# Two conditioned layers: Hyena, differential attention, gated feed-forward, spatial gating unit

A Trainium2 kernel in Tile, and a series of changes to it. Each change is traced through the code, then its result is given.

The kernel runs a front part with filters, transforms and projections, then attention, and then one list of `Step` objects that `run` traces in order, each with a use and, where needed, a load and a preparation. Large products use a seven-product block scheme (`M1` to `M7`), and in the list each operand is split by `hilo` into a high and a low half, so that `mm3` issues three matmuls into one PSUM bank. Weights, most split operands and intermediate blocks live in 40 slots of tag `u`, the residual stream in eight slots of tag `x`, and matmul results in eight banks. Side work such as `norm`, `mods1` and `gated` is written as generators that `Later.tick` advances after each step. Tile derives all semaphores from the traced reads and writes, so the order of the trace fixes which value each instruction sees.

## The inputs

The reference program's inputs, by name, type and shape:

~~~text
x: float32 [1, 1024, 1024]
c: float32 [1, 1024]
ctx: float32 [1, 256, 1024]
c_ctx: float32 [1024]
mod_w: float32 [2, 1024, 6144]
mod_b: float32 [2, 6144]
norm_mix_g: float32 [2, 1024]
norm_ffn_g: float32 [2, 1024]
ffn_w_up: float32 [2, 1024, 5632]
ffn_conv_w: float32 [2, 3, 5632]
ffn_conv_b: float32 [2, 5632]
ffn_w_down: float32 [2, 2816, 1024]
ab_w_in: float32 [1, 1024, 3072]
hy_conv_w: float32 [1, 3, 1536]
hy_conv_b: float32 [1, 1536]
hy_w1: float32 [1, 33, 64]
hy_b1: float32 [1, 64]
hy_freq: float32 [1, 2, 64]
hy_w2: float32 [1, 64, 64]
hy_b2: float32 [1, 64]
hy_w3: float32 [1, 64, 2048]
hy_bias: float32 [1, 2, 512]
da_lambda: float32 [1, 4, 64]
da_subln_g: float32 [1, 128]
ab_w_out: float32 [1, 1024, 1024]
sgu_w_in: float32 [1, 1024, 2048]
sgu_b_in: float32 [1, 2048]
sgu_ln_g: float32 [1, 1024]
sgu_ln_b: float32 [1, 1024]
sgu_w_s: float32 [1, 8, 128, 128]
sgu_b_s: float32 [1, 8, 128]
sgu_w_out: float32 [1, 1024, 1024]
final_norm_g: float32 [1024]
~~~

## The kernel

This version passes the check below. Parts that the changes do not touch are left out, as marked.

~~~python
import math
from contextlib import ExitStack
import numpy as np
import concourse.bass as bass
import concourse.tile as tile
from concourse import mybir
from concourse._compat import with_exitstack
from concourse.masks import make_identity
F32 = mybir.dt.float32
F32R = mybir.dt.float32r
AF = mybir.ActivationFunctionType
ALU = mybir.AluOpType
AX = mybir.AxisListType
PSUM = bass.MemoryType.PSUM
DRAM = bass.MemoryType.DRAM
MUL, ADD, SUB = ALU.mult, ALU.add, ALU.subtract
P = 128
D = 1024
S = 1024
CTX = 256
NK = D // P
FF = 2816
NF = FF // P
HEADS = 4
NKEY = S + CTX
CH = 256
DH = 64
F8, T4 = 7, 4
NU, EARLY, LATE, AHEAD, DAHEAD, MIXWAIT = 40, 3, 0, 3, 5, 1
N0, N1 = 6, 0
PP = 30
PB, LAG = 8, 3
NM, M0, M1, M2, MP, MV = 3, 4, 4, 3, 2, tuple(range(8))
SIDE = 27
OAHEAD = 1
MD, MY = 45, 3
SQM = "GGGVVVV"
E_W, E_D, E_O = "VGGVGGG", "GVGV", "GGVV"
E_M, E_11, E_21, E_S, E_2, E_3, E_4, E_5 = "VGVGVGVV", "VVGV", "GGGG", "VVVV", "VGGV", "VVVV", "VVVV", "VVVV"
PO = "wtap"
T3P = 1
SQ = 5
OG, OM5, OM3 = (0,), 5, 8
INP = (1,)
SF, SA, SU = "left", "right", "left"
FIRST = 4000
STQ = lambda nc: nc.scalar.dma_start
RT2 = math.sqrt(0.5)
EPS = 1e-6
COLS = [("c", 8), ("cctx", 8), ("nmix0", 8), ("nffn0", 8), ("nmix1", 8), ("nffn1", 8), ("fin", 8),
        ("modb0", 48), ("modb1", 48),
        ("fw00", 44), ("fw01", 44), ("fw02", 44), ("fb0", 44),
        ("fw10", 44), ("fw11", 44), ("fw12", 44), ("fb1", 44),
# ... lines 54 to 56 left out
CO, NCOL = {}, 0
# ... lines 58 to 60 left out
TWO_PI = 2.0 * math.pi
MAGIC = 12582912.0
HALF_TURN = 0.49999997
@with_exitstack
def tile_kernel(ctx: ExitStack, tc: tile.TileContext, ap: dict, out: bass.AP, stop=None):
    nc = tc.nc
    V, A, G, T = nc.vector, nc.scalar, nc.gpsimd, nc.tensor
# ... lines 68 to 70 left out
    def nm(s):
        uid[0] += 1
        return f"{s}_{uid[0]}"
    cpool = ctx.enter_context(tc.tile_pool(name="cpool", bufs=1))
    dram = ctx.enter_context(tc.tile_pool(name="dram", bufs=1, space=DRAM))
    def ctile(shape, dt, n):
        return cpool.tile(shape, dt, tag=n, name=n)
    cols = ctile([P, NCOL], F32, "cols")
    ld(cols, ap["cols"])
    def col(name, i=0):
        return cols[:, CO[name] + i : CO[name] + i + 1]
    def colr(name, a, b):
        return cols[:, CO[name] + a : CO[name] + b]
    ident = ctile([P, P], F32, "ident")
# ... lines 85 to 89 left out
    def stt(eng, o, a, sc, b, op0, op1):
        eng.scalar_tensor_tensor(out=o, in0=a, scalar=sc, in1=b, op0=op0, op1=op1)
    def binop(op):
        def f(eng, o, a, b):
            eng.tensor_tensor(out=o, in0=a, in1=b, op=op)
        return f
    add, sub, mul = binop(ADD), binop(SUB), binop(MUL)
    def split(hi, lo, x, ehi=None, elo=None):
        ehi, elo = ehi or A, elo or V
        if ehi is A:
            A.copy(out=hi, in_=x)
        else:
            ehi.tensor_scalar(out=hi, in0=x, scalar1=1.0, scalar2=0.0, op0=MUL, op1=ADD)
        sub(elo, lo, x, hi)
    def mm(o, l, r, st, sp):
        T.matmul(o, l, r, start=st, stop=sp)
    def mm3(o, lh, ll, rh, rl, st=True, sp=True):
        mm(o, lh, rh, st, False)
        mm(o, lh, rl, False, False)
        mm(o, ll, rh, False, sp)
# ... lines 110 to 141 left out
    def raw_unit(src):
        r = W.pool.tile([P, 1024], F32, tag=W.tag, name=nm("wraw"))
        ld(r.rearrange("p (k n) -> p k n", k=2) if len(src.shape) == 3 else r, src)
        return r
    def first():
        return tc.high_priority(FIRST)
    def wunit(src, elo=None):
        r = raw_unit(src)
        h = W.pool.tile([P, 1024], F32R, tag="whi", name=nm("whi"))
        l = W.pool.tile([P, 1024], F32R, tag="wlo", name=nm("wlo"))
        with first():
            split(h, l, r, A, elo or G)
        return h, l
    def mtile(ps, w, hhi, hlo, n=S):
        for c0 in range(0, n, 512):
            c = slice(c0, min(n, c0 + 512))
            for k in range(NK):
                kk = slice(k * P, (k + 1) * P)
                mm3(ps[:, c], w[0][:, kk], w[1][:, kk], hhi[k][:, c], hlo[k][:, c], k == 0, k == NK - 1)
# ... lines 161 to 163 left out
    A.activation(siluc, cols[:, 0:16], AF.Silu)
    def mod_acc(srcs, acc):
        for k in range(NK):
            r = raw_unit(srcs[k])
            sc = siluc[:, k : k + 1]
            if k == 0:
                A.activation(acc, r, AF.Copy, scale=sc)
            else:
                stt(V, acc, r, sc, acc, MUL, ADD)
            yield
    def mod_cols(ps, dst, acc, bias):
        for j in range(8):
            mm(ps[:, j : j + 1], acc[:, j * P : (j + 1) * P], ones[:, 0:1], True, True)
        add(V, dst, ps[:, 0:8], bias)
    def fold(name, gain, sc):
        t = ctile([P, 8], F32, name)
        stt(V, t, sc, 1.0, gain, ADD, MUL)
        return t
    def rstd_bcast(acc, n, scale, tp, newps, dg):
# ... lines 183 to 186 left out
        v = tp.tile([P, 8], F32, tag="sv", name=nm("sv"), bufs=2)
        V.tensor_scalar(out=v[:, :nt], in0=ps[:, :nt], scalar1=scale, scalar2=EPS, op0=MUL, op1=ADD)
        r = tp.tile([P, 8], F32, tag="sr", name=nm("sr"), bufs=2)
        G.tensor_tensor(out=r[:, :nt], in0=v[:, :nt], in1=mhalf[:, :nt], op=ALU.pow)
        R = newps()
        bcast(R, r, nt, dg)
        return R
    def bcast(R, r, nt, dg):
        for j in range(nt):
            V.tensor_scalar(out=dg[:, j * P : (j + 1) * P], in0=ident, scalar1=r[:, j : j + 1],
                            scalar2=None, op0=MUL)
        for c in range(0, nt * P, 512):
            w = min(512, nt * P - c)
            mm(R[:, c : c + w], ones, dg[:, c : c + w], True, True)
# ... lines 201 to 209 left out
    BLOCKS = ("B11", "B21", "B22", "T1", "T2", "T3", "T4")
    BOF = {"M1": "B11", "M2": "B21", "M3": "B22", "M4": "T4", "M5": "T1", "M6": "T2", "M7": "T3"}
    H0, H1 = slice(0, 512), slice(512, 1024)
    HALF = (H0, H1)
    WHERE = {"M1": [(0,), (1,)], "M2": [(0, 0)], "M6": [(0, 1), (1,)], "M7": [(1,)], "M4": [(1, 0)],
             "M5": [(1, 1), (0, 1)], "M3": [(0, 1)]}
    Hd = dram.tile([2, 2, 2, P, 2048], F32, name="Hd")
    x1d = dram.tile([2, P, 8, CH], F32, name="x1d")
    x2d = dram.tile([4, P, S], F32, name="x2d")
    yd = dram.tile([NK, P, S], F32, name="yd")
    Qd = dram.tile([HEADS, 2, P, S], F32, name="Qd")
    Kd = dram.tile([HEADS, 2, P, NKEY], F32, name="Kd")
    Vd = dram.tile([P, 10, 512], F32, name="Vd")
    lam_init = 0.8 - 0.6 * math.exp(0.0)
    nlam, sg = ctile([P, 1], F32, "nlam"), ctile([P, 1], F32, "sg")
    def r32(x):
        return x.bitcast(F32)
    def gated_sum(x, gate):
        def accum(m, j, p):
            for i, *l in WHERE[m]:
                n, q = 4 * i + j, p
                if l:
                    y = x[n][:, HALF[l[0]]]
                else:
                    y, q = x[n].rearrange("p (a n) -> p a n", a=2), p[:, None, :].to_broadcast([P, 2, 512])
                stt(V, y, q, gate[:, n : n + 1], y, MUL, ADD)
        return accum
    def layer0_front(fp):
        with ExitStack() as es:
            h8pool = es.enter_context(tc.tile_pool(name="h8", side=SA, reuse_waits="tile", bufs=2))
            tp = es.enter_context(tc.tile_pool(name="tmp0", side=SA, reuse_waits="tile", bufs=2))
            W.pool = es.enter_context(tc.tile_pool(name="w0", side=SA, reuse_waits="tile", bufs=2))
            hpool = es.enter_context(tc.tile_pool(name="h0", side=SA, reuse_waits="tile", bufs=1))
            pf = es.enter_context(tc.tile_pool(name="pf", reuse_waits="tile", bufs=2, space=PSUM))
            pj = es.enter_context(tc.tile_pool(name="pj", reuse_waits="tile", bufs=2, space=PSUM))
            def ps2(tag="pj"):
                return (pf if tag == "pf" else pj).tile([P, 1024], F32, tag=tag, name=nm(tag))
            def ps4():
                return ps2("pf").rearrange("p (r n) -> p r n", r=4)
            def t4(dt=F32):
                return tp.tile([P, S], dt, tag="t4", name=nm("t4"), bufs=T4)
            def f8(dt=F32):
                return fp.tile([P, 2, 4, CH], dt, tag="f8", name=nm("f8"))
            def f8z(dt=F32):
                return f8(dt).rearrange("p a b n -> p (a b) n")
            def h8(src, shape):
                t = h8pool.tile([P, 2048], F32, tag="h8", name=nm("h8"))
                st(t, src)
                return t.rearrange("p (a b c) -> p a b c", a=shape[0], b=shape[1])
            tbf = hpool.tile([P, 2, 8, P], F32, tag="tbf", name="tbf")
            tbi = hpool.tile([P, 2, 8, P], F32, tag="tbi", name="tbi")
            h2s = hpool.tile([P, S], F32R, tag="h2s", name="h2s")
            def filter_mlp():
                w1 = tp.tile([P, 64], F32, tag="fw1", name="fw1", bufs=1)
                w2 = tp.tile([P, 64], F32, tag="fw2", name="fw2", bufs=1)
# ... lines 265 to 269 left out
                ft = tp.tile([P, 2], F32, tag="ft", name="ft", bufs=1)
# ... lines 271 to 295 left out
            for k in range(NK):
                x = hpool.tile([P, S], F32, tag=f"hl{k}", name=f"x{k}")
# ... lines 298 to 300 left out
            for i in range(2):
                for k in range(NK):
                    r = hpool.tile([P, S], F32, tag=f"hh{k}", name=nm("mw"))
# ... lines 304 to 316 left out
            R = rstd_bcast(acc, S, 1.0 / D, tp, lambda: ps2("pf"), t4())
# ... lines 318 to 323 left out
            R = rstd_bcast(sq[:, 0], CTX, 1.0 / D, tp, lambda: ps2("pf"), sq[:, 1])
# ... lines 325 to 341 left out
            for k in range(NK):
                t = t4()
                V.tensor_scalar(out=t, in0=xk[k], scalar1=Ax[:, k : k + 1], scalar2=mods[0][:, k : k + 1], op0=MUL, op1=ADD)
                h = hpool.tile([P, S], F32R, tag=f"hh{k}", name=f"hh{k}")
                l = hpool.tile([P, S], F32R, tag=f"hl{k}", name=f"hl{k}")
# ... lines 347 to 353 left out
            def fwd(z, c, g, rs=range(4)):
                ps = ps4()
                for r in rs:
                    mm(ps[:, r], tbf[:, c, g * 4 + r], z[:, g * 4 + r], True, True)
                return ps
# ... lines 359 to 395 left out
            def dft_part(z, w):
# ... lines 397 to 413 left out
                X = f8()
# ... lines 415 to 428 left out
            def filters():
                h2r = h2s.rearrange("p (s r) -> p r s", r=8)
                for o in range(2):
# ... lines 432 to 445 left out
                    for half in range(2):
                        win = h8(ap["window"][half], (1, 8))[:, 0]
                        cs = slice(half * CH, (half + 1) * CH)
                        dsk = tp.tile([P, CH], F32, tag="dsk", name=nm("dsk"), bufs=1)
                        ld(dsk[0:1], ap["dskip"][o : o + 1, cs])
                        for sd in range(2):
# ... lines 452 to 459 left out
                            if sd == 0:
# ... lines 461 to 463 left out
                                f0 = tp.tile([P, CH], F32, tag="f0", name=nm("f0"), bufs=1)
# ... lines 465 to 469 left out
                            X = yield from dft_part(z, sd)
# ... lines 471 to 475 left out
            def spectrum(X, o, half):
                for par in range(2):
                    x = X[par]
                    H = h8(Hd[o, half, par], (2, 4))
# ... lines 480 to 487 left out
            def idft(Y):
# ... lines 489 to 493 left out
                E = ye
# ... lines 495 to 504 left out
                O = yo
# ... lines 506 to 527 left out
            def conv_chain(half):
# ... lines 529 to 531 left out
                for o in range(2):
                    X = yield from dft(z)
# ... lines 534 to 585 left out
            def to_time(a):
                ps = ps2()
                av = a.rearrange("p (s r) -> p r s", r=8)
                for r in range(8):
                    T.transpose(ps[:, r * P : (r + 1) * P], av[:, r], ident)
                return ps.rearrange("p (r c) -> p r c", r=8)
# ... lines 592 to 656 left out
            def proj_qk():
# ... lines 658 to 661 left out
                for h in range(HEADS):
                    for kind, dst in ((1, Kd), (0, Qd)):
# ... lines 664 to 668 left out
                        if late:
                            t = h8pool.tile([P, 2, S], F32R, tag="h8", name=nm("h8"))
# ... lines 671 to 684 left out
            def main():
                for gen in (proj_v(), proj_kc(), proj_hyena(), proj_qk()):
                    yield from gen
            def side():
                yield from filters()
                ld(tbi, ap["dfti"])
                for half in range(2):
                    yield from conv_chain(half)
                done.add("side")
            eager(main(), side())
    def attention(fp, x):
        with ExitStack() as es:
            def pool(name, bufs):
                return es.enter_context(tc.tile_pool(name=name, side=SA, reuse_waits="tile", bufs=bufs))
            ps_ = {c: pool(*{"t": ("att", 2), "w": ("wa", MP + 1), "a": ("at", 2), "p": ("p", PB)}[c]) for c in PO}
            tp, W.pool, ap_, pp = (ps_[c] for c in "twap")
            pools = {n: es.enter_context(tc.tile_pool(name=n, reuse_waits="tile", bufs=1, space=PSUM))
                     for n in ("s0", "tr", "s1", "pv")}
            def f8(dt):
                return fp.tile([P, 2048], dt, tag="f8", name=nm("f8"))
            def bank(tag="tr"):
                return pools[tag].tile([P, 512], F32, tag=tag, name=nm(tag))
            def scores_bank(m):
                return pools[f"s{m}"].tile([P, NKEY], F32, tag="s", name=nm("s"))
            def mods0():
                units = [(i, k) for i in range(NM) for k in range(NK)]
                raw = []
                for n, (i, k) in enumerate(units):
# ... lines 713 to 717 left out
                    if k == 0:
                        acc = tp.tile([P, 1024], F32, tag="macc", name=nm("macc"), bufs=1)
# ... lines 720 to 729 left out
            def load_head(h):
                if h % 2:
                    k = [tp.tile([P, NKEY], F32R, tag="k", name=nm("k"), bufs=4) for _ in range(4)]
                    q = [tp.tile([P, S], F32R, tag="q", name=nm("q"), bufs=2) for _ in range(2)]
                    v = tp.tile([P, 10, P], F32, tag="v", name=nm("v"), bufs=1)
# ... lines 735 to 747 left out
            def scores(q, m):
                q.s = scores_bank(m)
                for c in (slice(0, 512), slice(512, 1024), slice(1024, NKEY)):
                    mm(q.s[:, c], q.Q[m][:, q.qs], q.K[2 * m][:, c], True, False)
                    mm(q.s[:, c], q.Q[m][:, q.qs], q.K[2 * m + 1][:, c], False, True)
            def maximum(q):
                q.nx = sm.tile([P, 1], F32, tag="nx", name=nm("nx"), bufs=4)
                V.reduce_max(out=q.nx, in_=q.s, axis=AX.X, negate=True)
            def exponent(q, m):
                q.p.append(pp.tile([P, NKEY], F32, tag="p", name=nm("p"), bufs=PB))
                A.activation(q.p[m], q.s, AF.Exp, bias=q.nx, accum_out=q.l[:, m : m + 1])
            def factors(q):
                ri = sm.tile([P, 2], F32, tag="ri", name=nm("ri"), bufs=3)
                V.reciprocal(ri, q.l)
                V.tensor_copy(q.g.r0[:, q.j : q.j + 1], ri[:, 0:1])
                q.f = sm.tile([P, 1], F32, tag="f", name=nm("f"), bufs=3)
                stt(V, q.f, q.l[:, 0:1], ri[:, 1:2], nlam, MUL, MUL)
            def difference(q, e):
                A.activation(q.p[1], q.p[1], AF.Copy, scale=q.f)
                add(e, q.p[0], q.p[0], q.p[1])
            def transposes(q, i):
                k0, n = 4 * i, min(4, 10 - 4 * i)
                q.t = bank()
                for k in range(n):
                    T.transpose(q.t[:, k * P : (k + 1) * P], q.p[0][:, (k0 + k) * P : (k0 + k + 1) * P], ident)
# ... lines 773 to 788 left out
            def headnorm(g):
                sq, t, r0 = aux[:, 0], sm.tile([P, 4], F32, tag="rt", name=nm("rt")), g.r0
# ... lines 791 to 801 left out
                F = bank()
# ... lines 803 to 806 left out
            def two_rows(src, k, n=2):
                r = spare.pop(0) if spare else W.pool.tile([P, 2, 512], F32, tag="wraw", name=nm("wraw"))
                ld(r[:, :n], src[k : k + n].rearrange("k p n -> p k n"))
                return r
            def parts(name, tag):
                if tag == "p":
                    t = [pp.tile([P, NKEY], F32R, tag="p", name=nm("p"), bufs=PB) for _ in range(4)]
# ... lines 814 to 817 left out
                return hi, lo
            def operand(name, src):
                hi, lo = parts(name, "f8")
                raw = []
# ... lines 822 to 829 left out
            def operand3(name, a, b, c, op, tag, last=None):
                hi, lo = parts(name, tag)
                for k in (0, 2):
                    x, y, z = two_rows(a, k, 2 if k == 0 or last is None else 1), two_rows(b, k), two_rows(c, k)
                    yield
                    for i in range(2):
                        xi = x[:, i] if k + i < 3 or last is None else last
                        yi = y[:, i]
                        op(V, yi, xi, yi)
                        (sub if op is add else add)(V, yi, yi, z[:, i])
                        A.copy(out=hi[k + i], in_=yi)
                        sub(G, lo[k + i], yi, hi[k + i])
                        yield
            def stream():
                for i in range(NK):
                    x.append(ua.tile([P, S], F32, tag="x", name=nm("x")))
                    ld(x[i], ap["xT"][i])
                yield
            def operands():
                yield from operand("w1", ap["wabo"][0:4][:, :, H0])
                yield from operand("w2", ap["wabo"][4:8][:, :, H0])
                yield from operand("b1", yd[0:4][:, :, H0])
                wo = ap["wabo"]
                yield from operand3("w6", wo[0:4][:, :, H1], wo[4:8][:, :, H1], wo[0:4][:, :, H0], add, "p")
            def product(m):
                (wh, wl), (bh, bl) = wb["w" + m[1]], wb["b" + m[1]]
                accum = gated_sum(x, mods[0][:, 16:24])
                ps = [scores_bank(j // 2)[:, :1024] if j % 2 == 0 else None for j in range(4)]
                ps = [ps[j // 2 * 2][:, HALF[j % 2]] for j in range(4)]
                order = [(k, j) for j in range(4) for k in range(4)] if m != "M6" else [(k, j) for k in range(4) for j in range(4)]
                for n, (k, j) in enumerate(order):
                    js = slice(j * P, (j + 1) * P)
                    mm3(ps[j], wh[k][:, js], wl[k][:, js], bh[k], bl[k], k == 0, k == 3)
                    if k == 3:
                        accum(m, j, ps[j])
                    if n % 4 == 3:
                        yield
            class Obj:
                pass
            def heads():
# ... lines 870 to 889 left out
                def nrm():
                    if norms and next(norms[0], 1):
                        norms.pop(0)
                side, fill = operands(), iter(())
                for i in range(32 + LAG):
# ... lines 895 to 897 left out
                    if q:
                        if q.j == 0:
                            q.g.v = kqv[q.g.h][2]
                            q.g.r0 = sm.tile([P, 4], F32, tag="r0", name=nm("r0"), bufs=3)
                        q.K, q.Q, _ = kqv[q.g.h]
                        q.p, q.l = [], sm.tile([P, 2], F32, tag="l2", name=nm("l2"), bufs=3)
                        scores(q, 0)
                    if t:
                        if t.j % 2 == 0:
                            at = ap_.tile([P, 10, 2 * P], F32, tag="at", name=nm("at"))
# ... lines 908 to 975 left out
    sm = ctx.enter_context(tc.tile_pool(name="sm", reuse_waits="tile", bufs=2))
    x1 = []
    with tc.tile_pool(name="f0", side=SF, reuse_waits="tile", bufs=F8) as fp:
# ... lines 979 to 981 left out
        ua = ctx.enter_context(tc.tile_pool(name="x", side=SA, reuse_waits="tile", bufs=NK))
# ... lines 983 to 985 left out
    up = ctx.enter_context(tc.tile_pool(name="u", side=SU, reuse_waits="tile", bufs=NU))
    W.pool, W.tag = up, "u"
    sp = ctx.enter_context(tc.tile_pool(name="small", side=SU, reuse_waits="tile", bufs=2))
    pb = ctx.enter_context(tc.tile_pool(name="pb", reuse_waits="tile", bufs=8, space=PSUM))
    def xunit(dt=F32):
        return ua.tile([P, S], dt, tag="x", name=nm("x"))
    def unit(dt=F32):
        return up.tile([P, S], dt, tag="u", name=nm("u"))
    def bank():
        return pb.tile([P, 512], F32, tag="b", name=nm("b"))
    lo_turn = [0]
    def E(s, i):
        return V if s[i] == "V" else G
    def hilo(x, elo=None, new=unit):
        t = new(F32R)
        A.copy(out=t[:, H0], in_=x)
        sub(elo or G, t[:, H1], x, t[:, H0])
        return t[:, H0], t[:, H1]
    class Step:
        def __init__(self, use, prep=None, load=None, ahead=8, prep_ahead=None):
            self.use, self.prep, self.load, self.ahead, self.prep_ahead = use, prep, load, ahead, prep_ahead or AHEAD
    class Later:
        gens = []
        @classmethod
        def add(cls, gen, wait=0):
            cls.gens.append([gen, wait])
        @classmethod
        def tick(cls):
            for g in list(cls.gens):
# ... lines 1015 to 1020 left out
                else:
                    g[1] -= 1
    def run(steps):
        n = len(steps)
        loaded = prepped = 0
        for i, s in enumerate(steps):
            while loaded < n and loaded <= i + steps[loaded].ahead:
                if steps[loaded].load:
                    steps[loaded].load()
                loaded += 1
            while prepped < n and prepped <= i + steps[prepped].prep_ahead and prepped < loaded:
                if steps[prepped].prep:
                    with tc.high_priority(PP):
                        steps[prepped].prep()
                prepped += 1
            s.use()
            Later.tick()
        while Later.gens:
            Later.tick()
    class Stream:
        T = None
    class Squares:
        def __init__(self, acc):
            self.terms, self.n = [acc], 0
        def add(self, x):
            self.n += 1
            if self.n == 1:
                A.activation(self.terms[0], x, AF.Square)
                return
            sq = sp.tile([P, 512], F32, tag="sq", name=nm("sq"), bufs=4)
            A.activation(sq, x, AF.Square)
            e = SQM[self.n - 2]
            if e == "t":
                self.terms.append(sq)
            elif e == "a":
                add(V, self.terms[-1], self.terms[-1], sq)
            else:
                add(V if e == "V" else G, self.terms[0], self.terms[0], sq)
    def rstd(sqs, box):
        ps, terms = bank(), sqs.terms
        for j in range(4):
            for i, t in enumerate(terms):
                mm(ps[:, j : j + 1], t[:, j * P : (j + 1) * P], ones[:, 0:1], i == 0, i == len(terms) - 1)
        v = sp.tile([P, 4], F32, tag="sv", name=nm("sv"))
        V.tensor_scalar(out=v, in0=ps[:, 0:4], scalar1=1.0 / D, scalar2=EPS, op0=MUL, op1=ADD)
        G.tensor_tensor(out=v, in0=v, in1=mhalf[:, 0:4], op=ALU.pow)
        t = unit()
        for j in range(4):
            V.tensor_scalar(out=t[:, j * P : (j + 1) * P], in0=ident, scalar1=v[:, j : j + 1], scalar2=None, op0=MUL)
        yield 1
        R = bank()
        mm(R, ones, t[:, H0], True, True)
        A.copy(out=t[:, H1], in_=R)
        box.append(t[:, H1])
        yield N1
    def norm(x, sqs, l, a, b):
# ... lines 1077 to 1081 left out
        T = Stream.T
        def block(n, k, src, e):
            T[n][k] = hilo(src, e)
        for k in range(4):
            for i in (k, k + 4):
                mul(E(E_M, i), x[i][:, c], x[i][:, c], R)
                A.activation(x[i][:, c], x[i][:, c], AF.Identity, bias=b[:, i : i + 1], scale=a[:, i : i + 1])
            if l == 0:
                block("B11", k, x[k][:, H0], E(E_11, k))
                block("B21", k, x[k + 4][:, H0], E(E_21, k))
                yield 1
        if l == 0:
            return
        t3 = [unit(), unit()]
        t3 = [t3[k // 2][:, HALF[k % 2]] for k in range(4)]
        for k in range(4):
            y, z, e = x[k], x[k + 4], E(E_S, k)
            sub(e, t3[k], z[:, H1], y[:, H1])
            sub(e, y[:, H1], y[:, H1], y[:, H0])
            sub(e, y[:, H0], z[:, H1], y[:, H1])
            block("T2", k, y[:, H0], E(E_2, k))
            yield k % 2
        for k in range(4):
            block("T3", k, t3[k], E(E_3, k))
            yield k % 2
        for k in range(4):
            y, z = x[k], x[k + 4]
            sub(G if k % 2 else V, z[:, H0], z[:, H0], y[:, H0])
            block("T4", k, z[:, H0], E(E_4, k))
            yield k % 2
        for n, i in (("T1", 0), ("B22", 4)):
            for k in range(4):
                T[n][k] = hilo(x[i + k][:, H1], E(E_5, k), unit if i + k == 0 else xunit)
                yield k % 2
    def wsums(a11, a21, a12, a22):
        s2 = unit()[:, H0]
        sub(V, a11, a11, a21)
        sub(V, s2, a22, a11)
        add(V, a21, a21, a22)
        sub(V, a12, a12, s2)
        return s2
    def up_steps(src1, src2, post, ahead=8):
        st_ = {}
        def load(m):
            w = unit()
            ld(w, src1 if m == "M1" else src2)
            if m == "M1":
                st_["w1"], st_["q"] = w, {"M1": w[:, H0], "M2": w[:, H1]}
            else:
                st_["w2"] = w
        def prep(m):
            q = st_["q"]
            if m == "M6":
                w1, w2 = st_.pop("w1"), st_.pop("w2")
                s2 = wsums(w1[:, H0], w2[:, H0], w1[:, H1], w2[:, H1])
                q.update({"M4": w2[:, H1], "M7": w1[:, H0], "M6": s2, "M5": w2[:, H0], "M3": w1[:, H1]})
            st_[m] = hilo(q.pop(m), E(E_W, int(m[1]) - 1))
        def use(m):
            ps = bank()
            wh, wl = st_.pop(m)
            for k in range(4):
                kk = slice(k * P, (k + 1) * P)
                mm3(ps, wh[:, kk], wl[:, kk], *Stream.T[BOF[m]][k], k == 0, k == 3)
            if m == "M1":
                c1 = st_["c1"] = unit()
                A.copy(out=c1.rearrange("p (a n) -> p a n", a=2), in_=ps[:, None, :].to_broadcast([P, 2, 512]))
                return
            c1 = st_["c1"]
            if m == "M7":
                st_["c2"] = unit()
            c2 = st_.get("c2")
            for o, x in {"M2": [(c1, H0)], "M6": [(c1, H1)], "M4": [(c2, H0)], "M5": [(c2, H1), (c1, H1)],
                         "M3": [(c1, H1)], "M7": [(c2, H1)]}[m]:
                src = {"M7": c1, "M4": c2}.get(m, o)[:, x if m != "M4" else H1]
                add(V, o[:, x], src, ps)
            if m == "M3":
                post(c1, c2)
        return {m: Step(lambda m=m: use(m), lambda m=m: prep(m), (lambda m=m: load(m)) if m in ("M1", "M6") else None, ahead)
                for m in ORDER}
    ORDER = ("M1", "M2", "M6", "M7", "M4", "M5", "M3")
    def up_phase(pairs, post, early=0, late=0):
        ss = [up_steps(s1, s2, lambda c1, c2, i=i: post(i, c1, c2)) for i, s1, s2 in pairs]
        out = []
        for m in ORDER:
            out += [s[m] for s in ss[:early]]
        late = min(late, len(ss) - early)
        for s in ss[early : len(ss) - late]:
            out += [s[m] for m in ORDER]
        for m in ORDER:
            out += [s[m] for s in ss[len(ss) - late :]]
        return out
    def down_steps(nk, wsrc, bload, bprep, accum, done, x=None, resident=False, ahead=4, products=ORDER, prep_ahead=lambda m: None):
        w, bs, banks = {}, {}, {}
        sums = "M6" if "M6" in products else "M7"
        AOF = {"M1": "A11", "M2": "A12", "M3": "A12", "M4": "A22", "M5": "A21", "M7": "A11"}
        def quarter(q, k):
            if k % 2 == 0:
                n = min(2, nk - k)
                t, r = unit(), (q[2] == "2") * nk + k
                ld(t.rearrange("p (a n) -> p a n", a=2)[:, :n],
                   wsrc[r : r + n, :, HALF[q[1] == "2"]].rearrange("a p n -> p a n"))
                for i in range(n):
                    w[q, k + i] = t[:, HALF[i]]
        def load(m, k):
            for q in {"M1": ("A11",), "M2": ("A12",), sums: ("A11", "A12", "A21", "A22")}.get(m, ()):
                if (q, k) not in w:
                    quarter(q, k)
            if not resident:
                bs[m, k] = bload(m, k)
            if m == "M1" and x:
                for i in range(NK):
                    if k == (i + 3 if nk > NK else i * nk // NK):
                        x[0][i] = xunit()
                        ld(x[0][i], x[1][i])
        def prep(m, k):
            if m == sums:
                w["S2", k] = wsums(*[w[q, k] for q in ("A11", "A21", "A12", "A22")])
            src = w.pop(("S2", k)) if m == "M6" else w[AOF[m], k]
            bs[m, k] = (hilo(src, E(E_D, k % 4)), None if resident else bprep(m, k, bs[m, k]))
            if m in ("M7", "M4", "M5", "M3"):
                del w[AOF[m], k]
        def use(m, k):
            if k == 0:
                banks[m] = [bank() for _ in range(4)]
            ps = banks[m]
            (wh, wl), b = bs.pop((m, k))
            bh, bl = Stream.T[BOF[m]][k] if resident else b
            for j in range(4):
                js = slice(j * P, (j + 1) * P)
                s, e = k == 0, k == nk - 1
                if resident:
                    mm3(ps[j], bh[:, js], bl[:, js], wh, wl, s, e)
                else:
                    mm3(ps[j], wh[:, js], wl[:, js], bh, bl, s, e)
            if k < nk - 1:
                return
            for j in range(4):
                accum(m, j, ps[j])
            done(m)
        order = [(m, k) for m in products for k in range(nk)]
        if products is ORDER and nk <= NK and not resident:
            order = [(m, k) for m in ("M1", "M2") for k in range(nk - 1)] + [("M1", nk - 1), ("M2", nk - 1)] \
                + order[2 * nk :]
        return [Step(lambda m=m, k=k: use(m, k), lambda m=m, k=k: prep(m, k), lambda m=m, k=k: load(m, k), ahead, prep_ahead(m))
                for m, k in order]
    def spill(Td, k, b1, b2):
# ... lines 1228 to 1238 left out
        st(Td[3:5, :, k].rearrange("a p n -> p a n"), t.rearrange("p (a n) -> p a n", a=2))
    def in_place(m, k, y, z, t3, first="M6"):
        if m == first:
            if t3[k] is None:
                t = unit()
                t3[k : k + 2] = [t[:, H0], t[:, H1]]
            e = G if k in INP else V
            sub(e, t3[k], z[:, H1], y[:, H1])
            sub(e, y[:, H1], y[:, H1], y[:, H0])
            sub(e, y[:, H0], z[:, H1], y[:, H1])
        elif m == "M4":
            sub(G, z[:, H0], z[:, H0], y[:, H0])
        t, c = {"B11": (y, H0), "B21": (z, H0), "B22": (z, H1), "T1": (y, H1), "T2": (y, H0), "T3": (t3[k], H0),
                "T4": (z, H0)}[BOF[m]]
        return t[:, c]
    def spilled(Td, nk):
        box = {}
        def bload(m, k):
            n = 2 if k < nk // 2 * 2 - 2 else 1
            if k % 2 == 0 or n == 1:
                box[m] = unit()
                ld(box[m].rearrange("p (a n) -> p a n", a=2)[:, :n], Td[BLOCKS.index(BOF[m])][:, k : k + n])
            return box[m][:, HALF[k % 2 if n == 2 else 0]]
        return bload, lambda m, k, b: hilo(b)
    def residual(x, gate, dst, after):
        sqs = []
        accum = gated_sum(x, gate)
        def start():
            t = unit()
            sqs.extend(Squares(t[:, c]) for c in HALF)
        def finished(i, l):
            if not sqs:
                start()
            for j in range(4):
                y = x[4 * i + j][:, HALF[l]]
                sqs[l].add(y)
                if dst is not None:
                    st(dst[4 * i + j][:, HALF[l]], y)
        def done(m):
            if m in ("M2", "M4", "M5", "M3"):
                i, l = {"M2": (0, 0), "M4": (1, 0), "M5": (1, 1), "M3": (0, 1)}[m]
                finished(i, l)
                if sqs[l].n == 8:
                    after(l, sqs[l])
        return accum, done, start
    def then_norm(x, a, b, wait=1):
        return lambda l, sqs: Later.add(norm(x, sqs, l, a(), b()), 1 if l else wait)
    xs = [dram.tile([NK, P, S], F32, name=f"xs{i}") for i in range(4)]
    def out_proj(x):
        y, ts = [None] * NK, [None] * 4
        def bload(m, k):
            if m == "M7":
                for i in (k, k + 4):
                    y[i] = unit()
                    ld(y[i], yd[i])
        def bprep(m, k, _):
            return hilo(in_place(m, k, y[k], y[k + 4], ts, "M7"), E(E_O, k))
        acc, done, start = residual(x, mods[0][:, 16:24], xs[0], then_norm(x, lambda: A2[0], lambda: mods[0][:, 24:32]))
        start()
        if T3P:
            t = unit()
            G.memset(t[:, 0:1], 0.0)
            ts[0:2] = [t[:, H0], t[:, H1]]
        steps = down_steps(4, ap["wabo"], bload, bprep, acc, done, products=ORDER[3:], ahead=OAHEAD,
                           prep_ahead=lambda m: {'M7': 3, 'M4': 3, 'M5': OM5, 'M3': OM3}[m])
        for s in steps[4:]:
            s.ahead = 16
        prep = steps[SQ].prep
        steps[SQ].prep = lambda: (prep(), done("M2"))
        return steps
    A2 = [fold(f"A2{l}", colr(f"nffn{l}", 0, 8), mods[l][:, 32:40]) if l == 0 else None for l in range(2)]
    def ffn(l, after, dst):
        nk = NF // 2
        Td = dram.tile([7, P, nk, 512], F32, name=f"Td{l}")
        acts = {}
        def conv(c, f, box):
            a = unit()
            A.activation(a, c, AF.Identity, bias=col(f"fb{l}", f), scale=col(f"fw{l}1", f))
            stt(V, a[:, 1:], c[:, : S - 1], col(f"fw{l}0", f), a[:, 1:], MUL, ADD)
            yield 1
            stt(V, a[:, : S - 1], c[:, 1:], col(f"fw{l}2", f), a[:, : S - 1], MUL, ADD)
            box.append(a)
        def gated(f, c1, c2):
            box = []
            yield from conv(c2, NF + f, box)
            yield 1
            yield from conv(c1, f, box)
            u, g = box
            A.activation(g, g, AF.Silu)
            yield 1
            mul(V, g, g, u)
            acts[f] = g
            yield 1
            if f >= nk:
                yield from spill(Td, f - nk, acts.pop(f - nk), acts.pop(f))
        def post(f, c1, c2):
            Later.add(gated(f, c1, c2))
        x = [None] * NK
        order = [f for k in range(nk) for f in (k, k + nk)]
        steps = up_phase([(f, ap["wup"][l, f], ap["wup"][l, NF + f]) for f in order], post, early=EARLY, late=LATE)
        acc, done, _ = residual(x, mods[l][:, 40:48], dst, after(x))
        steps += down_steps(nk, ap["wdown"][l], *spilled(Td, nk), acc, done, (x, xs[2 * l]), ahead=DAHEAD)
        return steps
    def mods1():
        for i in range(NM - 4, 6):
            acc = unit()
            for _ in mod_acc(ap["modw1"][i] if i >= 0 else ap["modw0b"][i + 4], acc):
                yield MY
            yield 2
            if i < 0:
                c = slice((i + 6) * 8, (i + 7) * 8)
                mod_cols(bank(), mods[0][:, c], acc, colr("modb0", c.start, c.stop))
                continue
            mod_cols(bank(), mods[1][:, i * 8 : (i + 1) * 8], acc, colr("modb1", i * 8, (i + 1) * 8))
            if i == 1:
                A1.append(fold("A11", colr("nmix1", 0, 8), mods[1][:, 8:16]))
            if i == 4:
                A2[1] = fold("A21", colr("nffn1", 0, 8), mods[1][:, 32:40])
            yield 1
    A1 = []
    def sgu(x_src, dst):
        ud = dram.tile([NK, P, S], F32, name="ud")
        v, u, t3, k_ = [None] * NK, [None] * NK, [None] * 4, {}
        def post(m, c1, c2):
            for c, g in ((c1, m), (c2, m + 4)):
                A.activation(c, c, AF.Gelu, bias=col("sbu", g))
                st(ud[g], c)
        def consts():
            k_["bv"], k_["ws"], k_["tb"] = unit(), unit(), unit()
            ld(k_["bv"], ap["sbv"].partition_broadcast(P))
            ld(k_["ws"], ap["wsT"].rearrange("p g t -> p (g t)"))
            ld(k_["tb"], ap["bs"].partition_broadcast(P))
        def offsets():
            tb = k_["tb"]
            for c in HALF:
# ... lines 1374 to 1378 left out
                yield 1
        def accum(m, j, p):
            if m == "M1":
                for t in (j, j + 4):
                    v[t] = unit()
                    A.copy(out=v[t].rearrange("p (a n) -> p a n", a=2), in_=p[:, None, :].to_broadcast([P, 2, 512]))
                return
            for i, l in {"M2": [(0, 0)], "M6": [(None, 1), (1, 0)], "M7": [(1, 0), (1, 1)], "M4": [(1, 0)],
                         "M5": [(None, 1)], "M3": [(0, 1)]}[m]:
                y = v[j + 4 * l]
                if i is None:
                    y, p_ = y.rearrange("p (a n) -> p a n", a=2), p[:, None, :].to_broadcast([P, 2, 512])
                else:
                    y, p_ = y[:, HALF[i]], p
                add(V, y, y, p_)
        def bias():
            for t in range(NK):
                add(G, v[t], v[t], k_["bv"])
                yield 1
        def center(l):
            for t in range(4 * l, 4 * l + 4):
                x = v[t]
                A.activation(x, x, AF.Gelu)
                s = sp.tile([P, 2, 6], F32, tag="st", name=nm("st"), bufs=4)
                for i in range(2):
                    V.bn_stats(out=s[:, i], in_=x[:, HALF[i]])
                mv = sp.tile([P, 2], F32, tag="mv", name=nm("mv"), bufs=4)
                V.bn_aggr(out=mv, in_=s.rearrange("p a b -> p (a b)"))
                rs = sp.tile([P, 1], F32, tag="rs", name=nm("rs"), bufs=4)
# ... lines 1408 to 1422 left out
        def loads_u():
            for g in range(NK):
                u[g] = unit()
                ld(u[g], ud[g])
                if g % 2:
                    yield 1
        def done(m):
            if m == "M1":
                Later.add(bias(), 6)
            elif m == "M6":
                Later.add(offsets())
                Later.add(loads_u(), 2)
            elif m == "M4":
                Later.add(center(0))
            elif m == "M3":
                Later.add(center(1))
        def bprep(m, k, _):
            return hilo(in_place(m, k, u[k], u[k + 4], t3))
        steps = up_phase([(m, ap["wsu"][m], ap["wsu"][m + 4]) for m in range(4)], post, early=EARLY)
# ... lines 1442 to 1446 left out
        acc, dn, _ = residual(x, mods[1][:, 16:24], dst, then_norm(x, lambda: A2[1], lambda: mods[1][:, 24:32]))
        steps += down_steps(4, ap["wso"], lambda m, k: None, bprep, acc, dn, (x, x_src))
        return steps
    def final(x):
        def gen(l, sqs):
            box = []
            yield from rstd(sqs, box)
            for k in range(NK):
                y = x[k][:, HALF[l]]
                stt(V, y, y, col("fin", k), box[0], MUL, MUL)
                ld(out[k][:, HALF[l]], y)
        return lambda l, sqs: Later.add(gen(l, sqs), 1 - l)
    steps = out_proj(x1)
    if stop != "x1":
        mix1 = lambda x: then_norm(x, lambda: A1[0], lambda: mods[1][:, 0:8], N0)
        steps += ffn(0, mix1 if stop != "x2" else lambda x: lambda l, a: None, xs[1])
        Later.add(mods1(), MD)
    if stop not in ("x1", "x2"):
        steps += sgu(xs[1], xs[2])
    if stop not in ("x1", "x2", "x3"):
        steps += ffn(1, final, None)
    run(steps)
    if stop:
        return {stop: xs[int(stop[1]) - 1]}
def constants():
    f32 = np.float32
# ... lines 1473 to 1494 left out
    c["rope"] = np.stack([np.tile(cos, (2, 1)), np.tile(sin, (2, 1))])
    return {k: np.ascontiguousarray(v, dtype=f32) for k, v in c.items()}
def mt(w):
    K, M = w.shape
    return w.reshape(K // P, P, M // P, P).transpose(2, 1, 0, 3).reshape(M // P, P, K)
def layout(x, c, ctx, c_ctx, mod_w, mod_b, norm_mix_g, norm_ffn_g, ffn_w_up, ffn_conv_w, ffn_conv_b, ffn_w_down,
# ... lines 1501 to 1504 left out
    pad = lambda y: np.tile(np.asarray(y).reshape(-1), 2)[:, None]
# ... lines 1506 to 1539 left out
def kernel(**inputs):
# ... lines 1541 to 1544 left out
    ap = {k: nc.dram_tensor(k, y.shape, mybir.dt.from_np(y.dtype), kind="ExternalInput").ap()
          for k, y in arrays.items()}
    out = nc.dram_tensor("out_0_dram", (NK, P, S), F32, kind="ExternalOutput").ap()
# ... lines 1548 to 1553 left out
~~~

## The check

Each version is built for the chip and then run in the instruction-level simulator with its race detector on. The run must end, and the outputs must be finite and agree with the reference within bounds. A version can fail by a data race (a PSUM bank conflict among them), a semaphore race, a deadlock, NaN or inf, wrong values, a read of memory that it has not written, or a refusal by the build. The simulator fills memory that was never written with NaN and refuses most reads of bytes that still belong to an earlier tile. Tile gives a tile its slot at its first write; tiles of one tag take their slots in the order in which the code first writes them, while other ready work may be reordered; a deadlock over slots is found when the kernel is built.

## Change 1, to the kernel above

~~~diff
--- before.py
+++ after.py
@@ -211,8 +211,10 @@
     BOF = {"M1": "B11", "M2": "B21", "M3": "B22", "M4": "T4", "M5": "T1", "M6": "T2", "M7": "T3"}
     H0, H1 = slice(0, 512), slice(512, 1024)
     HALF = (H0, H1)
-    WHERE = {"M1": [(0,), (1,)], "M2": [(0, 0)], "M6": [(0, 1), (1,)], "M7": [(1,)], "M4": [(1, 0)],
-             "M5": [(1, 1), (0, 1)], "M3": [(0, 1)]}
+    CHAIN = {"M1": "X", "M6": "X", "M7": "X", "M4": "X", "M2": "Y", "M5": "Z", "M3": "Z"}
+    LAST = ("M4", "M2", "M3")
+    WHERE = {"M1": [(0, 0)], "M2": [(0, 0)], "M6": [(0, 1)], "M7": [(1, 1)], "M4": [(1, 0)], "M5": [(1, 1)], "M3": [(0, 1)]}
+    ALONE = {"M1": [(0,), (1,)], "M2": [(0, 0)], "M6": [(0, 1), (1,)]}
     Hd = dram.tile([2, 2, 2, P, 2048], F32, name="Hd")
     x1d = dram.tile([2, P, 8, CH], F32, name="x1d")
     x2d = dram.tile([4, P, S], F32, name="x2d")
@@ -224,9 +226,9 @@
     nlam, sg = ctile([P, 1], F32, "nlam"), ctile([P, 1], F32, "sg")
     def r32(x):
         return x.bitcast(F32)
-    def gated_sum(x, gate):
+    def gated_sum(x, gate, where=WHERE):
         def accum(m, j, p):
-            for i, *l in WHERE[m]:
+            for i, *l in where[m]:
                 n, q = 4 * i + j, p
                 if l:
                     y = x[n][:, HALF[l[0]]]
@@ -853,7 +855,7 @@
                 yield from operand3("w6", wo[0:4][:, :, H1], wo[4:8][:, :, H1], wo[0:4][:, :, H0], add, "p")
             def product(m):
                 (wh, wl), (bh, bl) = wb["w" + m[1]], wb["b" + m[1]]
-                accum = gated_sum(x, mods[0][:, 16:24])
+                accum = gated_sum(x, mods[0][:, 16:24], ALONE)
                 ps = [scores_bank(j // 2)[:, :1024] if j % 2 == 0 else None for j in range(4)]
                 ps = [ps[j // 2 * 2][:, HALF[j % 2]] for j in range(4)]
                 order = [(k, j) for j in range(4) for k in range(4)] if m != "M6" else [(k, j) for k in range(4) for j in range(4)]
~~~

The change reduces `WHERE` to one output quadrant per product, gives the attention's `product` the separate table `ALONE`, and defines `CHAIN` and `LAST`. Two things are to be checked: whether each quadrant of `x` still receives every product it needs through `residual` and `down_steps`, and whether `ALONE` has an entry, with the earlier targets, for every product that `product` is called with.

`down_steps` takes `banks[m] = [bank() for _ in range(4)]` for each product, opens each group at `k == 0`, and calls `accum(m, j, ps[j])` after the last `k`. A bank holds one product alone, so the entry in `WHERE` lists every place that product reaches. The earlier table sent M1, M6, M5 and M3 to `(0, 1)`, M1, M6, M7 and M4 to `(1, 0)`, and M1, M6, M7 and M5 to `(1, 1)`. `CHAIN` and `LAST` take no part in `gated_sum`, `residual` or `down_steps`.

`out_proj` runs `ORDER[3:]`, which is M7, M4, M5 and M3. That leaves M1, M2 and M6 to `product`, and `ALONE` has these three with their earlier targets, so this place holds.

In `out_proj`, M7 and M5 now go to `(1, 1)` only. Quadrant `(1, 0)` lacks M7 and `(0, 1)` lacks M5. In the down projection of `ffn`, `(0, 1)` receives M6 and M3, `(1, 0)` only M4, and `(1, 1)` M7 and M5. Three of the four quadrants of `x` hold wrong sums.

Verdict: it gives wrong values.

Result: the version gave wrong values.

~~~text
output 0 (1, 1024, 1024): relative error 1.257e+00 (under 2e-2 is asked for); farthest at (0, 930, 136): -49.38113784790039 for 75.02863311767578
~~~

## Change 2, to the kernel above

~~~diff
--- before.py
+++ after.py
@@ -1287,24 +1287,17 @@
     def out_proj(x):
         y, ts = [None] * NK, [None] * 4
         def bload(m, k):
-            if m == "M7":
+            if m == "M6":
                 for i in (k, k + 4):
                     y[i] = unit()
                     ld(y[i], yd[i])
         def bprep(m, k, _):
-            return hilo(in_place(m, k, y[k], y[k + 4], ts, "M7"), E(E_O, k))
+            return hilo(in_place(m, k, y[k], y[k + 4], ts))
         acc, done, start = residual(x, mods[0][:, 16:24], xs[0], then_norm(x, lambda: A2[0], lambda: mods[0][:, 24:32]))
         start()
-        if T3P:
-            t = unit()
-            G.memset(t[:, 0:1], 0.0)
-            ts[0:2] = [t[:, H0], t[:, H1]]
-        steps = down_steps(4, ap["wabo"], bload, bprep, acc, done, products=ORDER[3:], ahead=OAHEAD,
-                           prep_ahead=lambda m: {'M7': 3, 'M4': 3, 'M5': OM5, 'M3': OM3}[m])
-        for s in steps[4:]:
-            s.ahead = 16
-        prep = steps[SQ].prep
-        steps[SQ].prep = lambda: (prep(), done("M2"))
+        steps = down_steps(4, ap["wabo"], bload, bprep, acc, done, products=ORDER[2:], ahead=OAHEAD)
+        prep = steps[2].prep
+        steps[2].prep = lambda: (prep(), done("M2"))
         return steps
     A2 = [fold(f"A2{l}", colr(f"nffn{l}", 0, 8), mods[l][:, 32:40]) if l == 0 else None for l in range(2)]
     def ffn(l, after, dst):
@@ -1340,15 +1333,11 @@
         steps += down_steps(nk, ap["wdown"][l], *spilled(Td, nk), acc, done, (x, xs[2 * l]), ahead=DAHEAD)
         return steps
     def mods1():
-        for i in range(NM - 4, 6):
+        for i in range(6):
             acc = unit()
-            for _ in mod_acc(ap["modw1"][i] if i >= 0 else ap["modw0b"][i + 4], acc):
-                yield MY
+            for _ in mod_acc(ap["modw1"][i], acc):
+                yield 3
             yield 2
-            if i < 0:
-                c = slice((i + 6) * 8, (i + 7) * 8)
-                mod_cols(bank(), mods[0][:, c], acc, colr("modb0", c.start, c.stop))
-                continue
             mod_cols(bank(), mods[1][:, i * 8 : (i + 1) * 8], acc, colr("modb1", i * 8, (i + 1) * 8))
             if i == 1:
                 A1.append(fold("A11", colr("nmix1", 0, 8), mods[1][:, 8:16]))
@@ -1460,7 +1449,7 @@
     if stop != "x1":
         mix1 = lambda x: then_norm(x, lambda: A1[0], lambda: mods[1][:, 0:8], N0)
         steps += ffn(0, mix1 if stop != "x2" else lambda x: lambda l, a: None, xs[1])
-        Later.add(mods1(), MD)
+        Later.add(mods1(), 30)
     if stop not in ("x1", "x2"):
         steps += sgu(xs[1], xs[2])
     if stop not in ("x1", "x2", "x3"):
~~~

The change makes `out_proj` run `ORDER[2:]` with default preparation distances, drops its early `ts` tile, limits `mods1` to `modw1`, and starts `mods1` after 30 ticks. Two things are to be checked: whether `M6` is added into `x` exactly once across `attention` and `out_proj`, and whether all of `mods[0][:, 40:48]` is written before the gate of `ffn(0)` reads it.

In the kernel above `out_proj` runs `ORDER[3:]`, so M1, M2 and M6 belong to `attention`, where `operands` builds "w6" and `product` has a loop order for "M6". With `ORDER[2:]`, `down_steps` computes M6 again, and `WHERE["M6"]` adds it to `(0, 1)` and `(1,)` a second time. This fault changes values only and shows when outputs are compared.

With `NM` at 3, `range(NM - 4, 6)` begins at -1. That round reads `ap["modw0b"][i + 4]`, group 3, and `mod_cols` writes `slice((i + 6) * 8, (i + 7) * 8)`, columns 40 to 47 of `mods[0]`. In `attention`, `mods0` goes over `range(NM)`, groups 0 to 2, which by the same offset are columns 16 to 39. The new `range(6)` fills `mods[1]` only.

`ffn(0)` passes `mods[l][:, 40:48]` to `residual`. After the eleventh step of M1, `gated_sum` reads `gate[:, n : n + 1]` with `n` 0, column 40, which nothing has written. The run stops there, before any output could show the doubled M6.

Verdict: it reads memory that it has not written, or goes out of bounds.

Result: the version read memory that it had not written, or went out of bounds.

~~~text
RuntimeError: Attempt to read data for sbuf tensor mods0_71 (id: 10) accessed memory that's uninitialized
~~~

## Change 3, to the kernel above

This one passes the check and is taken as given; a later change starts from it.

~~~diff
--- before.py
+++ after.py
@@ -33,7 +33,7 @@
 NM, M0, M1, M2, MP, MV = 3, 4, 4, 3, 2, tuple(range(8))
 SIDE = 27
 OAHEAD = 1
-MD, MY = 45, 3
+MD, MY = 30, 3
 SQM = "GGGVVVV"
 E_W, E_D, E_O = "VGGVGGG", "GVGV", "GGVV"
 E_M, E_11, E_21, E_S, E_2, E_3, E_4, E_5 = "VGVGVGVV", "VVGV", "GGGG", "VVVV", "VGGV", "VVVV", "VVVV", "VVVV"
@@ -1095,23 +1095,23 @@
         t3 = [unit(), unit()]
         t3 = [t3[k // 2][:, HALF[k % 2]] for k in range(4)]
         for k in range(4):
-            y, z, e = x[k], x[k + 4], E(E_S, k)
+            y, z, e = x[k], x[k + 4], V if k < 3 else G
             sub(e, t3[k], z[:, H1], y[:, H1])
             sub(e, y[:, H1], y[:, H1], y[:, H0])
             sub(e, y[:, H0], z[:, H1], y[:, H1])
-            block("T2", k, y[:, H0], E(E_2, k))
+            block("T2", k, y[:, H0], G if k % 2 else V)
             yield k % 2
         for k in range(4):
-            block("T3", k, t3[k], E(E_3, k))
+            block("T3", k, t3[k], G if k % 2 else V)
             yield k % 2
         for k in range(4):
             y, z = x[k], x[k + 4]
             sub(G if k % 2 else V, z[:, H0], z[:, H0], y[:, H0])
-            block("T4", k, z[:, H0], E(E_4, k))
+            block("T4", k, z[:, H0], G if k % 2 else V)
             yield k % 2
         for n, i in (("T1", 0), ("B22", 4)):
             for k in range(4):
-                T[n][k] = hilo(x[i + k][:, H1], E(E_5, k), unit if i + k == 0 else xunit)
+                T[n][k] = hilo(x[i + k][:, H1], G if k % 2 else V, unit if i + k == 0 else xunit)
                 yield k % 2
     def wsums(a11, a21, a12, a22):
         s2 = unit()[:, H0]
~~~

## Change 4, on top of change 3

~~~diff
--- before.py
+++ after.py
@@ -33,7 +33,7 @@
 NM, M0, M1, M2, MP, MV = 3, 4, 4, 3, 2, tuple(range(8))
 SIDE = 27
 OAHEAD = 1
-MD, MY = 30, 3
+MD, MY = 45, 3
 SQM = "GGGVVVV"
 E_W, E_D, E_O = "VGGVGGG", "GVGV", "GGVV"
 E_M, E_11, E_21, E_S, E_2, E_3, E_4, E_5 = "VGVGVGVV", "VVGV", "GGGG", "VVVV", "VGGV", "VVVV", "VVVV", "VVVV"
@@ -1095,7 +1095,7 @@
         t3 = [unit(), unit()]
         t3 = [t3[k // 2][:, HALF[k % 2]] for k in range(4)]
         for k in range(4):
-            y, z, e = x[k], x[k + 4], V if k < 3 else G
+            y, z, e = x[k], x[k + 4], E(E_S, k)
             sub(e, t3[k], z[:, H1], y[:, H1])
             sub(e, y[:, H1], y[:, H1], y[:, H0])
             sub(e, y[:, H0], z[:, H1], y[:, H1])
@@ -1135,7 +1135,7 @@
                 w1, w2 = st_.pop("w1"), st_.pop("w2")
                 s2 = wsums(w1[:, H0], w2[:, H0], w1[:, H1], w2[:, H1])
                 q.update({"M4": w2[:, H1], "M7": w1[:, H0], "M6": s2, "M5": w2[:, H0], "M3": w1[:, H1]})
-            st_[m] = hilo(q.pop(m), E(E_W, int(m[1]) - 1))
+            st_[m] = hilo(q.pop(m))
         def use(m):
             ps = bank()
             wh, wl = st_.pop(m)
~~~

The change restores `MD` to 45 and the `E_S` engine choice in `norm`, and lets `hilo` in `up_steps` use its default engine for every weight's low half. Two things are to be checked: whether the GPSIMD subtractions for `M1` and `M4` read weights that `wsums` has put in their final state, and whether `mods1` appends to `A1` before `norm` reads `A1[0]`.

`E_W` is "VGGVGGG", so only M1 and M4 move to GPSIMD. M1 is `w[:, H0]` of the first weight, and its `hilo` is traced before the preparation of M6, the only caller of `wsums` here. The later in-place `sub(V, a11, a11, a21)` must wait for that read. M4 is `w2[:, H1]`, passed as `a22`; `wsums` writes `a11`, `s2`, `a21` and `a12`, and only reads `a22`. All operands are `unit()` tiles in SBUF, which GPSIMD can reach. Each `hilo` tile is first written by `A.copy`, so the slot order does not depend on the engine, and `MD` is the printed 45.

`mods1` waits 45 ticks. Part of `tick` is left out; counting a yield of v as v ticks, the rounds for -1, 0 and 1 take 26, 27 and 26 up to `A1.append`, about 125 in all. `a()` is called when `sqs[0].n` is 8, after M4 in the down projection of `ffn(0)`: step 16 + 154 + 55 = 225. The append, and `mods[1][:, 0:8]` from round 0, are traced first, as in the printed kernel, which has the same `MD`, `MY` and steps and passes.

Verdict: it passes the check.

Result: the version passed the check.

## Change 5, to the kernel above

~~~diff
--- before.py
+++ after.py
@@ -1043,19 +1043,13 @@
         def __init__(self, acc):
             self.terms, self.n = [acc], 0
         def add(self, x):
-            self.n += 1
-            if self.n == 1:
-                A.activation(self.terms[0], x, AF.Square)
-                return
             sq = sp.tile([P, 512], F32, tag="sq", name=nm("sq"), bufs=4)
             A.activation(sq, x, AF.Square)
-            e = SQM[self.n - 2]
-            if e == "t":
+            self.n += 1
+            if self.n <= 6:
+                add(G, self.terms[0], self.terms[0], sq)
+            else:
                 self.terms.append(sq)
-            elif e == "a":
-                add(V, self.terms[-1], self.terms[-1], sq)
-            else:
-                add(V if e == "V" else G, self.terms[0], self.terms[0], sq)
     def rstd(sqs, box):
         ps, terms = bank(), sqs.terms
         for j in range(4):
@@ -1084,18 +1078,18 @@
             T[n][k] = hilo(src, e)
         for k in range(4):
             for i in (k, k + 4):
-                mul(E(E_M, i), x[i][:, c], x[i][:, c], R)
+                mul(G if i in (1, 3, 5) else V, x[i][:, c], x[i][:, c], R)
                 A.activation(x[i][:, c], x[i][:, c], AF.Identity, bias=b[:, i : i + 1], scale=a[:, i : i + 1])
             if l == 0:
-                block("B11", k, x[k][:, H0], E(E_11, k))
-                block("B21", k, x[k + 4][:, H0], E(E_21, k))
+                block("B11", k, x[k][:, H0], V)
+                block("B21", k, x[k + 4][:, H0], G)
                 yield 1
         if l == 0:
             return
         t3 = [unit(), unit()]
         t3 = [t3[k // 2][:, HALF[k % 2]] for k in range(4)]
         for k in range(4):
-            y, z, e = x[k], x[k + 4], E(E_S, k)
+            y, z, e = x[k], x[k + 4], V if k < 3 else G
             sub(e, t3[k], z[:, H1], y[:, H1])
             sub(e, y[:, H1], y[:, H1], y[:, H0])
             sub(e, y[:, H0], z[:, H1], y[:, H1])
~~~

The change makes `Squares.add` put every square in an `sq` tile, summing the first six into `terms[0]` and appending the last two, and fixes the engines of several `norm` operations. Two things are to be checked: whether `terms[0]` holds written data when the first `add` reads it, and whether the four `sq` slots suffice while both halves' appended terms wait for `rstd`.

`start` in `residual` makes `t = unit()` and gives each half, `t[:, c]`, to a `Squares`, whose constructor stores it as `self.terms = [acc]`. Neither writes the tile. In the kernel above the first call wrote it with `A.activation(self.terms[0], x, AF.Square)`. Now the first square goes to `sq`, `self.n` becomes 1, and `add(G, self.terms[0], self.terms[0], sq)` reads `terms[0]` as an input.

The first such call comes from `out_proj`. The preparation of `steps[SQ]` calls `done("M2")`, which runs `finished(0, 0)` and then `sqs[0].add(y)` for `x[0][:, H0]`. The `G.memset` in `out_proj` fills one column of the separate tile for `ts`, so it gives no data here. The read meets bytes of a `u` tile that was never written.

The `sq` slots are enough. Squares one to six are each released by their addition, and two per half are kept, four over both halves for four slots. The unwritten accumulator alone decides; on a chip the leftover bytes would enter the sum of squares.

Verdict: it reads memory that it has not written, or goes out of bounds.

Result: the version read memory that it had not written, or went out of bounds.

~~~text
RuntimeError: Attempt to read data for sbuf tensor u_1003_5956 (id: 727) accessed memory that's uninitialized
~~~
